# A change to a kernel

A Trainium2 kernel in raw Bass. Each change is traced through the code before it is run; then its result is given, and at the end why.

## The inputs

From the reference program:

~~~python
D_MODEL = 1024
BATCH = 1
SEQ = 256
DEPTH = 1
N_META = 16
EPS = 1e-6
SB_HEADS = 8
SB_HEAD_DIM = D_MODEL // 16
SB_WIDTH = SB_HEADS * SB_HEAD_DIM
SB_BLOCK = 128
GLA_HEADS = 4
GLA_DV = D_MODEL // 8
GLA_DK = GLA_DV // 2
GLA_WIDTH = GLA_HEADS * GLA_DV
GLA_KW = GLA_HEADS * GLA_DK
GLA_GATE_RANK = 16
GLA_TAU = 16.0
GLA_CHUNK = 64
MIX_WIDTH = SB_WIDTH + GLA_WIDTH
IN_SPLITS = [SB_WIDTH, SB_WIDTH, SB_WIDTH, GLA_KW, GLA_KW, GLA_WIDTH, GLA_WIDTH, GLA_GATE_RANK]
IN_COLS = sum(IN_SPLITS)
PEER_HEADS = 8
PEER_NKEYS = 128
PEER_TOPK = 16
PEER_QDIM = 128
PEER_HALF = PEER_QDIM // 2
N_EXPERTS = PEER_NKEYS * PEER_NKEYS
PEER_BLOCK = 256
N_HEADS = 8
HEAD_DIM = 128
ATTN_WIDTH = N_HEADS * HEAD_DIM
N_IDX_HEADS = 8
IDX_DIM = 64
TOPK_MAX = 256
CONV_WIDTH = D_MODEL
CONV_K = 3
D_FF = ((8 * D_MODEL // 3 + 255) // 256) * 256
Q_BLOCK = 128
IDX_SCALE = (N_IDX_HEADS ** -0.5) * (IDX_DIM ** -0.5)
PROJ_WIDTH = int(sum(_PROJ_SIZES))
_drawn_inputs = setup_inputs
def setup_inputs(seed=0):
    out = dict(first_inputs(seed))
    for name, value in second_inputs(seed + 1).items():
        if name != "x":
            out[name + "_2"] = value
    return out
def setup_inputs(seed=0):
    import zlib
    import numpy as np
    out = dict(_drawn_inputs(seed))
    spreads = {}
    factors = {'norm_ffn_g_2': 4.068, 'norm_final_g_2': 2.824}
    for name, (base, spread) in spreads.items():
        noise = np.random.default_rng([zlib.crc32(name.encode()), seed]).standard_normal(out[name].shape)
        drawn = base * np.exp(spread * noise) if base else spread * noise
        out[name] = __import__('jax').numpy.asarray(drawn.astype(out[name].dtype))
    for name, factor in factors.items():
        out[name] = (out[name] * factor).astype(out[name].dtype)
    return out
~~~

## The kernel

This version passes the check below. Parts that the changes do not touch are left out, as marked.

~~~python
import math
from contextlib import ExitStack
import numpy as np
import concourse.bass as bass
from concourse import mybir
F32 = mybir.dt.float32
F32R = mybir.dt.float32r
BF16 = mybir.dt.bfloat16
U32 = mybir.dt.uint32
ALU = mybir.AluOpType
ACT = mybir.ActivationFunctionType
AX = mybir.AxisListType
P = 128
D = 1024
C = D // P
META = 16
REAL = 256
T = META + REAL
# ... lines 19 to 29 left out
ROW = 2 * D
# ... lines 31 to 38 left out
D_FF = ((8 * D // 3 + 255) // 256) * 256
FF = D_FF // P
NEG = -(2.0 ** 100)
TAKEN = -(2.0 ** 127)
COLS = 128
BLOCK = 1024
RING = 4
LEAD = 2
def stages():
    counts = [("w_in_features", 16), ("w_in_values", 8), ("w_out", 8), ("w_peer_q", 8),
              ("w_in_2_features", 44),
              ("w_in_2_values", 8), ("w_in_2_gates", 16), ("w_conv_out_2", 8), ("w_attn_out_2", 8), ("w_out_2", 8),
              ("w_gate_up_2", 2 * D_FF // COLS), ("w_down_2", D_FF // COLS)]
# ... lines 52 to 56 left out
FIRST, COUNT, BLOCKS = stages()
# ... lines 58 to 67 left out
TILE0 = {}
_at = 0
for _name, _n in (("w_in_features", 16), ("w_in_values", 12), ("w_out", 8), ("w_peer_q", 8),
                  ("w_in_2_features", 44), ("w_in_2_values", 12),
                  ("w_in_2_gates", 16), ("w_conv_out_2", 8), ("w_attn_out_2", 8), ("w_out_2", 8), ("w_gate_up_2", 2 * FF)):
    TILE0[_name] = _at
    _at += _n
BANKS = 4
TILES = _at
BANK = [g % 2 if g < TILE0["w_out"] else g % BANKS for g in range(TILES)]
ORD = [BANK[:g].count(BANK[g]) for g in range(TILES)]
BEFORE = [[BANK[:g].count(bank) for bank in range(BANKS)] for g in range(TILES + 1)]
# ... lines 80 to 86 left out
def build(nc, stream, rows_dram, small_dram, keys_dram, kiwi_dram, gain_dram, x_dram, gain_rows_dram, meta_2_dram, out_dram):
    with ExitStack() as ctx:
        def sb(name, shape, dt=F32):
            return ctx.enter_context(nc.sbuf_tensor(name, shape, dt))
        def sem(name):
            return ctx.enter_context(nc.semaphore(name))
        ps = ctx.enter_context(nc.psum_tensor("ps", [P, 8, 512], F32))
        work = sb("work", [P, NKEYS * REAL])
        ring = sb("ring", [P, RING, BLOCK])
# ... lines 96 to 103 stand in the diff
        zeros = sb("zeros", [P, P])
        ident = sb("ident", [P, P])
        iota = sb("iota", [P, NKEYS])
        gain_rows = sb("gain_rows", [P, 2 * D])
        gain_f, gain_mix = gain_rows[:, 0:D], gain_rows[:, D:2 * D]
        meta_tok = sb("meta_tok", [META, D])
        x_meta_parts = sb("x_meta_parts", [P, C * PAIR], F32R)
        x_meta = x_meta_parts[:, :].rearrange("p (c r m) -> p c r m", c=C, r=2)
        spare = sb("spare", [P, 2 * T])
# ... lines 113 to 115 left out
        x_parts = {n: (tokens_of(x_hi, n), tokens_of(x_lo, n)) for n in (T, REAL)}
# ... lines 117 to 122 left out
        def carve(sizes, offsets=None):
            at, parts = 0, {}
            for name, n in sizes:
                parts[name] = work[:, at:at + n]
                if offsets is not None:
                    offsets[name] = at
                at += n
            assert at <= NKEYS * REAL, at
            return parts
        W = 3 * P
        one = carve([("feat", 16 * T), ("ones_t", T), ("vtok", 3 * D), ("kbd", 4 * P), ("vbd", 512),
# ... lines 134 to 161 left out
        sqh, rh = one["ke"], one["qall"][:, 0:2 * D].rearrange("p (k n) -> p k n", k=2)
# ... lines 163 to 171 left out
        for name, n in (("qp", PH * REAL), ("sc", CHAINS * 2 * NKEYS), ("v", 2 * TOPK), ("cand", SPREAD),
# ... lines 173 to 176 left out
                        ("diag", DIAGS * P), ("product", 2 * D), ("scaled", D), ("normed", D), ("stats", 24)):
# ... lines 178 to 184 left out
        two = carve([("feat2", 60 * T), ("v2", 3 * D), ("kidup", T), ("wi", 16), ("score", 2 * T),
# ... lines 186 to 189 left out
        feat2 = two["feat2"].rearrange("p (n t) -> p n t", n=60)
        v2 = two["v2"].rearrange("p (k n) -> p k n", k=3)
        score = two["score"].rearrange("p (t n) -> p t n", t=2)
        rel = two["rel"].rearrange("p (t n) -> p t n", t=2)
        selb = two["selb"].rearrange("p (t n) -> p t n", t=2)
        lm = two["lm"].rearrange("p (t n) -> p t n", t=2)
        pr = two["pr"].rearrange("p (t n) -> p t n", t=2)
        pT = two["pT"].rearrange("p (t n) -> p t n", t=2)
        ya = two["ya"].rearrange("p (c t) -> p c t", c=C)
# ... lines 199 to 207 stand in the diff
        sq_late = work[:, NKEYS * REAL - C * T:]
        landed = [sem(f"landed{i}") for i in range(RING)]
        block_begun, w_hi_ready, w_lo_ready = sem("block_begun"), sem("w_hi_ready"), sem("w_lo_ready")
        x_hi_ready, x_lo_ready = sem("x_hi_ready"), sem("x_lo_ready")
        keys_landed, kiwi_landed = sem("keys_landed"), sem("kiwi_landed")
        x_landed = [sem(f"x_landed{i}") for i in range(4)]
        small_landed, stored = sem("small_landed"), sem("stored")
        zeroed, consts = sem("zeroed"), sem("consts")
        vec_step, act_step, pool_step = sem("vec_step"), sem("act_step"), sem("pool_step")
        tile_ready = sem("tile_ready")
        tile_taken = [sem(f"tile_taken{i}") for i in range(BANKS)]
        squares_ready, folded, sum_ready, root_ready, normed = (
            sem(n) for n in ("squares_ready", "folded", "sum_ready", "root_ready", "normed"))
        glr_ready, glr_taken, gate_logits_ready, gate_biased, gate_soft = (
            sem(n) for n in ("glr_ready", "glr_taken", "gate_logits_ready", "gate_biased",
                             "gate_soft"))
        kbd_ready, z0_ready, z_ready, z_taken, soft_ready, sp_ready, s_ready, d_ready, a_ready = (
            sem(n) for n in ("kbd_ready", "z0_ready", "z_ready", "z_taken", "soft_ready", "sp_ready",
                             "s_ready", "d_ready", "a_ready"))
        vbd_ready, sb_out_ready, sb_mixed, pe_used_sp = (
            sem(n) for n in ("vbd_ready", "sb_out_ready", "sb_mixed", "pe_used_sp"))
        z0_taken, q_zeroed = sem("z0_taken"), sem("q_zeroed")
        k_wide, wide_ready, wide_taken, mix_hi, mix_lo = (
            sem(n) for n in ("k_wide", "wide_ready", "wide_taken", "mix_hi", "mix_lo"))
        head_sq, head_sum, head_logged, head_rooted = (
            sem(n) for n in ("head_sq", "head_sum", "head_logged", "head_rooted"))
        q_exp_in, q_exp, q_decayed, k_exp, k_decayed, k_used = (
            sem(n) for n in ("q_exp_in", "q_exp", "q_decayed", "k_exp", "k_decayed", "k_used"))
        gla_masked, gla_out_ready, silu_ready, gla_mixed = (
            sem(n) for n in ("gla_masked", "gla_out_ready", "silu_ready", "gla_mixed"))
        residual, meta_values_ready = sem("residual"), sem("meta_values_ready")
        key_scores_ready, key_scores_taken, tops_shifted, tops_exp, experts_chosen, gates_ready = (
            sem(n) for n in ("key_scores_ready", "key_scores_taken", "tops_shifted", "tops_exp",
                             "experts_chosen", "gates_ready"))
        row_landed = [sem(f"row_landed{i}") for i in range(ROWS)]
        row_used, dotted, diag_ready, x_turned = (
            sem(n) for n in ("row_used", "dotted", "diag_ready", "x_turned"))
        gains_landed = sem("gains_landed")
        tok_scaled, tok_rooted, tok_kept, tok_normed, tok_turned, kept_turned, tok_squared = (
            sem(n) for n in ("tok_scaled", "tok_rooted", "tok_kept", "tok_normed", "tok_turned", "kept_turned", "tok_squared"))
        early_hi, early_lo, xn_copied = sem("early_hi"), sem("early_lo"), sem("xn_copied")
        meta_hi, meta_lo = sem("meta_hi"), sem("meta_lo")
        kiwi_ready, kiwi_taken, idx_ready, idx_taken = (
            sem(n) for n in ("kiwi_ready", "kiwi_taken", "idx_ready", "idx_taken"))
        logits_ready, masked_ready, probs_ready, probs_scaled, probs_turned, turned_taken = (
            sem(n) for n in ("logits_ready", "masked_ready", "probs_ready", "probs_scaled",
                             "probs_turned", "turned_taken"))
        attn_ready, attn_taken, conv_ready, sigmoid_ready, conv_gated, mixed_ready = (
# ... lines 256 to 261 stand in the diff
        X_CONV, X_ATTN, X_MIXED, X_FFN = X_MIX + 1, X_MIX + 2, X_MIX + 3, X_MIX + 4
        HIDDEN0 = 2 * (X_FFN + 1)
        def split_hi(act, b, turn=None):
            if b >= BLOCKS:
                return
            t, k = (0, b % RING) if turn is None else (turn, b % RING)
            act.wait_ge(landed[k], t * 16 + 16 * (b // RING + 1))
            if turn is not None or b >= RING:
                act.wait_ge(block_begun, t * RING + (b - RING + 2))
            nc.scalar.activation(w_hi[:, k, :], ring[:, k, :], ACT.Copy).then_inc(w_hi_ready, 1)
        def split_lo(dve, b, turn=None):
            if b >= BLOCKS:
                return
            t, k = (0, b % RING) if turn is None else (turn, b % RING)
            dve.wait_ge(w_hi_ready, t * RING + (b + 1))
            nc.vector.tensor_tensor(w_lo[:, k, :], ring[:, k, :], w_hi[:, k, :].bitcast(F32),
                                    ALU.subtract).then_inc(w_lo_ready, 1)
        def operand_hi(act, n, src, ready, value, each=1, halves=(0, 1)):
            tokens = src.shape[2]
            for half in halves:
                if ready is not None:
                    act.wait_ge(ready, value + each * half)
                c = slice(4 * half, 4 * half + 4)
                nc.scalar.activation(x_parts[tokens][0][:, c, :], src[:, c, :], ACT.Copy).then_inc(x_hi_ready, 1)
        def operand_lo(dve, n, src, halves=(0, 1)):
            tokens = src.shape[2]
            for half in halves:
                dve.wait_ge(x_hi_ready, 2 * n + half + 1)
                c = slice(4 * half, 4 * half + 4)
                nc.vector.tensor_tensor(x_parts[tokens][1][:, c, :], src[:, c, :],
                                        x_parts[tokens][0][:, c, :].bitcast(F32),
                                        ALU.subtract).then_inc(x_lo_ready, 1)
        def bank_is_free(eng, g, turn=None):
            if turn is not None:
                eng.wait_ge(tile_taken[BANK[g]], turn + ORD[g])
            elif ORD[g]:
                eng.wait_ge(tile_taken[BANK[g]], ORD[g])
        def tile_is_taken(eng, g):
            eng.wait_ge(tile_taken[BANK[g]], ORD[g] + 1)
        def tiles_are_taken(eng, g):
            for bank in range(BANKS):
                if BEFORE[g][bank]:
                    eng.wait_ge(tile_taken[bank], BEFORE[g][bank])
        def norm_bank(k):
            return 2 if k == 2 else 7
        def bank_of(g):
            return ps[:, BANK[g], :]
        block = ctx.enter_context(nc.Block())
        @block.sync
        def _(sp):
# ... lines 312 to 320 left out
            with sp.Fori(1, BLOCKS // RING) as i:
# ... lines 322 to 327 left out
            for n in range(4):
                sp.wait_ge(out_ready, n + 1)
                part = slice(512 * n, 512 * n + 512)
                sp.dma_start(out_dram[:, part], ffa["out"][:, part]).then_inc(stored, 16)
            sp.wait_ge(stored, 64)
        @block.gpsimd
        def _(pool):
# ... lines 335 to 385 left out
            for n in range(C):
                tile_is_taken(pool, TILE0["w_conv_out_2"] + n)
                g.tensor_tensor(yco[:, n, :], yco[:, n, :], feat2[:, GB + n, META:],
# ... lines 389 to 391 left out
        @block.tensor
        def _(pe):
            mm = nc.tensor.matmul
            def norm(k, tokens):
                pe.wait_ge(folded, k + 1)
                mm(ps[:, norm_bank(k), 0:tokens], ones[:, 0:P], var[:, 0:tokens], start=True,
                   stop=True).then_inc(sum_ready, 1)
            def parts_ready(b, turn=0):
                pe.wait_ge(w_lo_ready, turn * RING + (b + 1))
            def column_block(b, g, tokens, turn=0, tile_turn=None, owed=False, operand=None, skip=0):
                parts_ready(b, turn)
                bank_is_free(pe, g, tile_turn)
                k, (xh, xl), out = b % RING, x_parts[tokens], bank_of(g)[:, 0:tokens - skip]
                products = [(c, part) for c in range(C) for part in ("hh", "hl")] + [(c, "lh") for c in range(C)]
                if operand is not None:
                    products = [(c, part) for part in ("hh", "lh", "hl") for c in range(C)]
                for n, (c, part) in enumerate(products):
                    w = w_lo if part == "lh" else w_hi
                    x = xl if part == "hl" else xh
                    if operand is not None and c % 4 == 0 and part != "lh":
                        pe.wait_ge(x_hi_ready if part == "hh" else x_lo_ready, 2 * operand + c // 4 + 1)
                    last = mm(out, w[:, k, c * P:(c + 1) * P], x[:, c, skip:], start=n == 0, stop=n == 3 * C - 1)
# ... lines 414 to 430 stand in the diff
                pe.wait_ge(meta_hi, layer)
                pe.wait_ge(meta_lo, layer)
                for n in range(COUNT[name] // 2):
                    b, g = FIRST[name] + 2 * n, TILE0[name] + 3 * n
                    k = b % RING
                    parts_ready(b + 1)
                    for j in range(3):
                        bank_is_free(pe, g + j)
                        out = bank_of(g + j)[:, 0:2 * COLS].rearrange("p (k n) -> p k n", k=2)
                        at = META + (j - 1) * P
                        for c in range(C):
                            hi = w_hi[:, k:k + 2, c * P:(c + 1) * P]
                            lo = w_lo[:, k:k + 2, c * P:(c + 1) * P]
                            if j == 0:
                                i = mm(out[0:PAIR], x_meta[:, c, :, :], hi, start=c == 0, stop=False)
                                if c == 0:
                                    i.then_inc(block_begun, 1)
                                last = mm(out[0:PAIR], x_meta[:, c, :, :], lo, start=False, stop=c == C - 1)
                                if c == 0 and n:
                                    last.then_inc(block_begun, 1)
                                continue
                            mm(out, xh[:, c, at:at + P], hi, start=c == 0, stop=False)
                            mm(out, xh[:, c, at:at + P], lo, start=False, stop=False)
                            last = mm(out, xl[:, c, at:at + P], hi, start=False, stop=c == C - 1)
                        last.then_inc(tile_ready, 1)
                        if between is not None:
# ... lines 457 to 465 left out
            def feature_block(n):
                column_block(n, n, T, operand=0 if n == 0 else None, skip=FEAT_SKIP[n])
# ... lines 468 to 509 left out
            def suffix_sums(h):
                pe.wait_ge(sp_ready, h + 1)
                if h < 8:
# ... lines 513 to 518 left out
                    mm(ps[:, 7, P:2 * P], ones[:, 0:P], s[:, 2 * P:W], start=False, stop=True,
                       skip_group_check=True).then_inc(s_ready, 1)
# ... lines 521 to 527 left out
            def meta_values(half):
                tile_is_taken(pe, TILE0["w_in_values"] + (6, 9)[half])
# ... lines 530 to 599 left out
            b0, g0 = FIRST["w_out"], TILE0["w_out"]
            mh, ml = x_parts[REAL]
            def mix_pass(k, step):
# ... lines 603 to 606 left out
                for c in ((4, 5, 6, 7), (0, 1), (2, 3))[step]:
                    for w, x in ((w_hi, mh), (w_hi, ml), (w_lo, mh)):
                        last = mm(out, w[:, slot, c * P:(c + 1) * P], x[:, c, :], start=step == 0 and first is None,
                                  stop=step == 2 and c == 3 and w is w_lo)
                        if step == 0 and k == 0 and c == 4 and w is w_hi:
                            last.then_inc(block_begun, 1)
                        first = last if first is None else first
                if step == 2:
                    if k:
                        first.then_inc(block_begun, 1)
                    last.then_inc(tile_ready, 1)
# ... lines 618 to 647 left out
            b0, g0 = FIRST["w_peer_q"], TILE0["w_peer_q"]
# ... lines 649 to 658 left out
            def open_rows(t):
                for c in range(C):
                    mm(ps[:, Y_BANK[t] + c // 4, P * (c % 4):P * (c % 4) + P],
                       res[:, c, META + P * t:META + P * t + P], ident[:, :], start=c % 4 == 0, stop=False,
                       skip_group_check=True)
# ... lines 664 to 704 left out
            def open_sums(chunks):
                for c in chunks:
                    tile_is_taken(pe, TILE0["w_out_2"] + c)
                    for t in range(2):
                        mm(ps[:, 4 + 2 * t + c // 4, P * (c % 4):P * (c % 4) + P],
                           res[:, c, META + P * t:META + P * t + P], ident[:, :], start=c % 4 == 0, stop=True,
                           skip_group_check=True)
            def row_tile(b, t, turn=0, n=0):
                parts_ready(b, turn)
                pe.wait_ge(x_lo_ready, turn * RING + (n + 1))
# ... lines 715 to 717 left out
                for x, w in ((x_hi, w_hi), (x_hi, w_lo), (x_lo, w_hi)):
                    for j in range(2):
                        last = mm(ps[:, 4 + 2 * t + j, :], x[:, at:at + P], w[:, k, 512 * j:512 * j + 512],
                                  start=False, stop=True, skip_group_check=True)
                        first = last if first is None else first
# ... lines 723 to 727 left out
            b0, g0 = FIRST["w_in_2_features"], TILE0["w_in_2_features"]
            for n in range(4):
                column_block(b0 + n, g0 + n, T, operand=X_MIX if n == 0 else None, skip=SKIP_2[n])
# ... lines 731 to 743 left out
            for n in range(16):
                t, h = n // 8, n % 8
                if n % 2 == 0:
                    column_block(b0 + 4 + n // 2, g0 + 4 + n // 2, T, skip=SKIP_2[4 + n // 2])
                if n == 0:
                    tiles_are_taken(pe, g0 + 4)
# ... lines 750 to 754 left out
                mm(ps[:, 4 + n % 2, 0:seen], feat2[rows, QI + h // 2, META + P * t:META + P * t + P],
                   two["kidup"][rows, 0:seen], start=True, stop=True).then_inc(idx_ready, 1)
            for n in range(3, 11, 2):
                with pe.Fori(n, n + 2) as i:
                    for k in range(RING):
                        column_block(b0 + k, g0 + k, T, i, i, skip=SKIP_2[n * RING])
            value_blocks("w_in_2_values")
            def attention_scores(n):
# ... lines 763 to 766 left out
                mm(ps[:, 4, 0:seen], feat2[:, QF + h, META + P * t:META + P * t + P],
                   feat2[:, KF + h, 0:seen], start=True, stop=True).then_inc(logits_ready, 1)
# ... lines 769 to 788 left out
                for c in range(t + 1):
                    last = mm(o, v2[:, 1 + c, cols], pT[:, n % 2, P * (c + 1):P * (c + 2)], start=False,
                              stop=c == t)
                last.then_inc(attn_ready, 1)
            b0, g0 = FIRST["w_in_2_gates"], TILE0["w_in_2_gates"]
            pe.wait_ge(idx_taken, 16)
# ... lines 795 to 801 stand in the diff
                if n == 0:
                    tiles_are_taken(pe, g0)
                if n >= 2:
                    attention_values(n - 2)
                if 1 <= n < 17:
                    attention_turn(n - 1)
                if n < 15:
                    attention_scores(n + 1)
            for n in range(2, 8):
                column_block(FIRST["w_conv_out_2"] + n, TILE0["w_conv_out_2"] + n, REAL)
            columns("w_attn_out_2", REAL, X_ATTN)
            columns("w_out_2", REAL, X_MIXED)
# ... lines 814 to 820 stand in the diff
                    first, _ = row_tile(b0 + k, 0, i, HIDDEN0 + k)
                    first.then_inc(block_begun, 1)
                    row_tile(b0 + k, 1, i, HIDDEN0 + k)
            for t in range(2):
                for k in range(turns * RING, FF):
                    _, last = row_tile(b0 + k, t, 0, HIDDEN0 + k)
                last.then_inc(down_ready, 1)
        @block.scalar
        def _(act):
# ... lines 830 to 838 left out
            def root(k):
# ... lines 840 to 842 left out
                link(a(rstd[:, 0:n], ps[:, norm_bank(k), 0:n], ACT.Ln, scale=1.0 / D, bias=eps[:, 0:1]))
                a(rstd[:, 0:n], rstd[:, 0:n], ACT.Exp, scale=-0.5).then_inc(root_ready, 1)
            def take(g, out, tokens, turn=0, rows=P):
                act.wait_ge(tile_ready, turn + g + 1)
                a(out, bank_of(g)[0:rows, 0:tokens], ACT.Copy).then_inc(tile_taken[BANK[g]], 1)
            def ahead(b, turn=None):
                split_hi(act, b + LEAD, turn)
            def value_tiles(name, out):
                for n in range(COUNT[name] // 2):
                    ahead(FIRST[name] + 2 * n)
                    ahead(FIRST[name] + 2 * n + 1)
                    for j in range(n % 2, 3, 2):
                        rows = P if j else PAIR
                        take(TILE0[name] + 3 * n + j, out[0:rows, j, 2 * COLS * n:2 * COLS * (n + 1)], 2 * COLS, rows=rows)
# ... lines 857 to 863 left out
            def take_feature(n):
                take(n, feat[:, FEAT_AT[n], FEAT_SKIP[n]:], T - FEAT_SKIP[n])
# ... lines 866 to 941 left out
            def mixed_hi(c, ready, at):
                act.wait_ge(ready, at)
                a(x_parts[REAL][0][:, c, :], mix[:, c, :], ACT.Copy).then_inc(mix_hi, 1)
            for s in range(16):
# ... lines 946 to 962 left out
                if s == 12:
                    head_squares(two_banks(sqh), ps[:, 2:4, :], gla_out_ready, 1)
                    tiles_are_taken(act, 16)
                    a(sil, feat[:, 12:16, META:], ACT.Silu).then_inc(silu_ready, 1)
# ... lines 967 to 970 left out
            act.wait_ge(tile_ready, TILE0["w_out"])
# ... lines 972 to 1036 left out
            def turned_part(half, tokens):
                n = tokens.stop - tokens.start
# ... lines 1039 to 1041 left out
            def part_hi(at, half, tokens, signal):
                src, c = turned_part(half, tokens)
                act.wait_ge(tok_turned, at)
                a(x_parts[T][0][:, c, tokens], src, ACT.Copy).then_inc(signal, 1)
            def part_copy(half, tokens, signal, at):
                act.wait_ge(signal, at)
                src, c = turned_part(half, tokens)
                a(xn_late[:, c, tokens], src, ACT.Copy).then_inc(xn_copied, 1)
# ... lines 1050 to 1083 left out
            for half in range(2):
                part_hi(4 + half, half, slice(META + P, T), x_hi_ready)
            b0, g0 = FIRST["w_in_2_features"], TILE0["w_in_2_features"]
            ahead(b0)
            for half in range(2):
                part_copy(half, slice(META + P, T), x_lo_ready, 2 * X_MIX + half + 1)
# ... lines 1090 to 1092 left out
            for n in range(4):
                if n > 1:
                    ahead(b0 + n)
                take(g0 + n, feat2[:, n, SKIP_2[n]:], T - SKIP_2[n])
# ... lines 1097 to 1100 left out
            for n in range(4, 12):
                if n > 4:
                    ahead(b0 + n)
                take(g0 + n, feat2[:, n, SKIP_2[n]:], T - SKIP_2[n])
            for n in range(3, 11, 2):
                with act.Fori(n, n + 2) as i:
                    for k in range(RING):
                        ahead(b0 + k, i)
                        skip = SKIP_2[n * RING]
                        take(g0 + k, feat2[:, i * RING + k, skip:], T - skip, i * RING)
# ... lines 1111 to 1130 left out
                a(ya[:, 4 * q:4 * q + 4, P * t:P * t + P],
                  ps[:, 6 + n % 2, :].rearrange("p (h m) -> p h m", h=4), ACT.Copy).then_inc(attn_taken, 1)
            for n in range(18):
                if n < 16:
                    ahead(FIRST["w_in_2_gates"] + n)
                else:
# ... lines 1137 to 1143 stand in the diff
                if n > 15:
                    take(TILE0["w_conv_out_2"] + n - 16, yco[:, n - 16, :], REAL)
                if 1 <= n < 17:
                    turned(n - 1)
                if n >= 2 and (n - 2) % 4 == 3:
                    outputs((n - 2) // 4)
            for n in range(2, 8):
# ... lines 1151 to 1156 stand in the diff
            for n in range(8):
                ahead(FIRST["w_attn_out_2"] + n)
            act.wait_ge(tile_ready, TILE0["w_out_2"])
            operand_hi(act, X_MIXED, ya, mixed_ready, 1)
            for n in range(8):
                ahead(FIRST["w_out_2"] + n)
                if n % 2:
                    tile_is_taken(act, TILE0["w_out_2"] + n - 1)
                    tile_is_taken(act, TILE0["w_out_2"] + n)
                    square(res[:, :, META:], sq_r, n // 2)
            root(2)
            operand_hi(act, X_FFN, tokens_of(sq_late, REAL), normed, 2 * 2 + 1)
            b0, g0 = FIRST["w_gate_up_2"], TILE0["w_gate_up_2"]
            def gate_tiles(turn=None):
                t = 0 if turn is None else turn
                for k in range(RING):
# ... lines 1173 to 1182 stand in the diff
                gate_tiles(i)
            def row_operand(src, b, turn=None):
                ahead(b, turn)
# ... lines 1186 to 1191 stand in the diff
                for k in range(RING):
                    row_operand(hidden[:, i * RING + k, :], b0 + k, i)
            for n in range(FF // RING * RING, FF):
                row_operand(hidden[:, n, :], b0 + n)
            for t in range(2):
                act.wait_ge(down_ready, t + 1)
                a(final_sq[:, t, :, :], ps[:, 4 + 2 * t:6 + 2 * t, :], ACT.Square,
                  accum_out=final_sum[:, t:t + 1]).then_inc(final_step, 1)
                act.wait_ge(final_step, 2 * t + 1)
                a(final_rstd[:, t:t + 1], final_sum[:, t:t + 1], ACT.Ln, scale=1.0 / D,
# ... lines 1202 to 1204 left out
        @block.vector
        def _(dve):
# ... lines 1207 to 1212 left out
            tt, ts, stt = v.tensor_tensor, v.tensor_scalar, v.scalar_tensor_tensor
            def fold(k, sq, piece):
                n = T if k == 0 else REAL
                dve.wait_ge(squares_ready, 4 * k + piece + 1)
                if piece:
                    link(tt(sq[:, 0:2, :], sq[:, 0:2, :], sq[:, 2 * piece:2 * piece + 2, :], ALU.add))
                if piece == 3:
                    tt(var[:, 0:n], sq[:, 0, :], sq[:, 1, :], ALU.add).then_inc(folded, 1)
                    dve.wait_ge(folded, k + 1)
            def norm(k, src, gain, dst, sq=None):
                n = T if k == 0 else REAL
                at = SMALL[gain][0]
                for piece in range(4):
                    if sq is not None:
                        fold(k, sq, piece)
                for half in range(2):
                    c = slice(4 * half, 4 * half + 4)
                    link(tt(dst[:, c, :], src[:, c, :], small[:, at + 4 * half:at + 4 * half + 4].unsqueeze(2)
                            .broadcast_to([P, 4, n]), ALU.mult))
                dve.wait_ge(root_ready, k + 1)
                for half in range(2):
                    c = slice(4 * half, 4 * half + 4)
                    tt(dst[:, c, :], dst[:, c, :], rstd[:, 0:n].unsqueeze(1).broadcast_to([P, 4, n]),
                       ALU.mult).then_inc(normed, 1)
            def take(g, out, tokens, turn=0, rows=P):
                dve.wait_ge(tile_ready, turn + g + 1)
                v.tensor_copy(out, bank_of(g)[0:rows, 0:tokens]).then_inc(tile_taken[BANK[g]], 1)
            def ahead(b, turn=None):
                split_lo(dve, b + LEAD, turn)
            def value_tiles(name, out):
                for n in range(COUNT[name] // 2):
                    ahead(FIRST[name] + 2 * n)
                    ahead(FIRST[name] + 2 * n + 1)
                    for j in range(1 - n % 2, 3, 2):
                        rows = P if j else PAIR
                        take(TILE0[name] + 3 * n + j, out[0:rows, j, 2 * COLS * n:2 * COLS * (n + 1)], 2 * COLS, rows=rows)
# ... lines 1249 to 1257 left out
            tt(x_meta[:, :, 1, :], tokens_of(sq1, T)[:, :, 0:META], x_meta[:, :, 0, :].bitcast(F32),
               ALU.subtract).then_inc(meta_lo, 1)
            ahead(-1)
            def take_feature(n):
                take(n, feat[:, FEAT_AT[n], FEAT_SKIP[n]:], T - FEAT_SKIP[n])
            def gate_bias():
                dve.wait_ge(gate_logits_ready, 1)
                bg = SMALL["b_gate"][0]
                for j in range(2):
                    ts(gx[:, j, :], ps[:, 4 + j, 0:T], small[:, bg + j:bg + j + 1], None,
                       ALU.add).then_inc(gate_biased, 1)
            def cumulate():
                dve.wait_ge(gate_soft, 1)
                link(stt(gx, gx, 0.0, gl, ALU.min, ALU.subtract))
                for j in range(2):
                    link(v.tensor_tensor_scan(gl[:, j, :], one["ones_t"], gx[:, j, :], 0.0, ALU.mult, ALU.add))
                link(ts(bcum, gl, 1.0 / GLA_TAU, None, ALU.mult))
                ts(nbc, bcum[:, :, META - 1:META + P:P], -1.0, None, ALU.mult)
                for j in range(2):
                    grp = bcum[:, j, META:].rearrange("p (i s) -> p i s", s=SUB)
                    link(tt(dq[:, j, :].rearrange("p (i s) -> p i s", s=SUB), grp,
                            grp[:, :, SUB // 2 - 1:SUB // 2].broadcast_to([P, SUBS, SUB]), ALU.subtract))
                ts(dq, dq, -CLAMP, CLAMP, ALU.max, ALU.min).then_inc(q_exp_in, 1)
            def decayed_queries():
# ... lines 1282 to 1293 left out
                for r in (1, 0):
                    tt(km[:, :, r, :], km[:, :, 0, :], feat[:, 10:12, 0:META], ALU.mult).then_inc(k_wide, 1)
                tt(kx, kx, feat[:, 10:12, META:META + P], ALU.mult).then_inc(k_wide, 1)
# ... lines 1297 to 1336 left out
            def scaled(n):
                if n < 8:
                    dve.wait_ge(z_ready, n + 1)
                    stt(zm[:, n, :], ps[:, 5, 0:W], SB_DIM ** -0.5, one["hide"], ALU.mult,
                        ALU.add).then_inc(z_taken, 1)
# ... lines 1342 to 1344 left out
            def softplus(n, cols):
# ... lines 1346 to 1348 left out
                stt(sp_[:, n % 2, 0:cols], zm[:, n, 0:cols], 0.0, soft[:, n % 2, 0:cols], ALU.max,
                    ALU.add).then_inc(sp_ready, 1)
            def log_weight(n, cols):
                dve.wait_ge(s_ready, n + 1)
                bank = 4 if n == 8 else 7
                tt(zm[:, n, 0:cols], zm[:, n, 0:cols], ps[:, bank, 0:cols], ALU.subtract).then_inc(d_ready, 1)
            def meta_value_blocks(half):
                cols = slice(256 * half, 256 * half + 256)
                dve.wait_ge(meta_values_ready, half + 1)
                tt(one["vbd"][:, cols], ps[:, 5, cols], one["bdm"][:, cols], ALU.mult).then_inc(vbd_ready, 1)
# ... lines 1359 to 1416 left out
            def add_tiles(name, norm_id, sq, done=0):
                for n in range(8):
# ... lines 1419 to 1421 left out
                    dve.wait_ge(tile_ready, g + 1)
                    tt(res[:, n, META:], res[:, n, META:], bank_of(g)[:, 0:REAL], ALU.add).then_inc(
# ... lines 1424 to 1447 left out
            def route_step(c, step):
# ... lines 1449 to 1501 left out
                else:
                    stt(expert[:, TOPK * c:TOPK * c + TOPK], R["i1"], float(NKEYS), R["i2"], ALU.mult,
                        ALU.add).then_inc(experts_chosen, 1)
# ... lines 1505 to 1560 left out
            def part_lo(half, tokens, ready, at, signal):
# ... lines 1562 to 1566 left out
                tt(x_parts[T][1][:, c, tokens], src, x_parts[T][0][:, c, tokens].bitcast(F32),
# ... lines 1568 to 1572 left out
            for n in range(SLOTS):
# ... lines 1574 to 1601 left out
                elif k == 34:
                    dve.wait_ge(meta_hi, 2)
                    tt(x_meta[:, :, 1, :], xn_late[:, :, 0:META], x_meta[:, :, 0, :].bitcast(F32),
# ... lines 1605 to 1608 left out
            b0, g0 = FIRST["w_in_2_features"], TILE0["w_in_2_features"]
            for half in range(2):
                part_lo(half, slice(META + P, T), x_hi_ready, 2 * X_MIX + half + 1, x_lo_ready)
# ... lines 1612 to 1620 left out
            for t in range(2):
                seen = META + P * (t + 1)
                for h in range(IDX_HEADS):
# ... lines 1624 to 1631 left out
                    if h:
                        link(tt(score[:, t, 0:seen], score[:, t, 0:seen], out, ALU.add))
                part = score[:, t, P * t:seen]
                link(tt(part, part, two["vis"], ALU.add))
            top8 = two["top8"]
            b = b0 + 12
            for t in range(2):
# ... lines 1639 to 1649 left out
                link(tt(part, part, two["vis"], ALU.add))
            at = SMALL["conv"][0]
            u = feat2[:, CU:CU + 8, :]
            for c in range(C):
                ahead(b)
                b += 1
                if c == 0:
                    tiles_are_taken(dve, g0 + CB + 8)
                w = [small[:, at + C * k + c:at + C * k + c + 1] for k in range(CONV_K)]
                link(tt(u[:, c, SKIP_2[CU]:], u[:, c, SKIP_2[CU]:], feat2[:, CC + c, SKIP_2[CU]:], ALU.mult))
                link(ts(yc[:, c, :], u[:, c, META:], w[2], None, ALU.mult))
                for k in (1, 0):
                    off = META - (CONV_K - 1) + k
                    link(stt(yc[:, c, :], u[:, c, off:off + REAL], w[k], yc[:, c, :], ALU.mult, ALU.add))
                i = tt(yc[:, c, :], yc[:, c, :], feat2[:, CB + c, META:], ALU.mult)
                link(i) if c < C - 1 else i.then_inc(conv_ready, 1)
# ... lines 1666 to 1671 stand in the diff
                seen = META + P * (t + 1)
                dve.wait_ge(logits_ready, n + 1)
                if n >= 2:
                    dve.wait_ge(probs_ready, n - 1)
                m = lm[:, n % 2, 0:seen]
                link(stt(m, ps[:, 4, 0:seen], HEAD_DIM ** -0.5, selb[:, t, 0:seen], ALU.mult, ALU.add))
                link(v.tensor_reduce(stat[:, n:n + 1], m, AX.X, ALU.max))
# ... lines 1679 to 1681 left out
                dve.wait_ge(probs_ready, n + 1)
                link(v.reciprocal(stat[:, 48 + n:49 + n], stat[:, 32 + n:33 + n]))
                link(ts(pr[:, n % 2, 0:META], pr[:, n % 2, META:PAIR], stat[:, 48 + n:49 + n], None, ALU.mult))
                m = pr[:, n % 2, META:META + seen]
                ts(m, m, stat[:, 48 + n:49 + n], None, ALU.mult).then_inc(probs_scaled, 1)
            mask_logits(0)
# ... lines 1688 to 1693 stand in the diff
            for n in range(8):
                ahead(FIRST["w_conv_out_2"] + n)
            operand_lo(dve, X_ATTN, ya)
            dve.wait_ge(sigmoid_ready, 1)
            for n in range(8):
                ahead(FIRST["w_attn_out_2"] + n)
                g = TILE0["w_attn_out_2"] + n
                dve.wait_ge(tile_ready, g + 1)
                gated = tt(yc[:, n, :], bank_of(g)[:, 0:REAL], feat2[:, GA + n, META:], ALU.mult)
                gated.then_inc(tile_taken[BANK[g]], 1)
                dve.wait_ge(tile_taken[BANK[g]], ORD[g] + 1)
                dve.wait_ge(conv_gated, n + 1)
                i = tt(ya[:, n, :], yc[:, n, :], yco[:, n, :], ALU.add)
                if n % 4 == 3:
                    i.then_inc(mixed_ready, 1)
            operand_lo(dve, X_MIXED, ya)
            add_tiles("w_out_2", 2, tokens_of(sq_late, REAL))
# ... lines 1711 to 1725 stand in the diff
                part = slice(k * REAL, (k + 1) * REAL)
                tt(x_lo[:, part], src, x_hi[:, part].bitcast(F32), ALU.subtract).then_inc(x_lo_ready, 1)
                ahead(b, turn)
            b0 = FIRST["w_down_2"]
            with dve.Fori(0, FF // RING) as i:
                for k in range(RING):
                    row_operand(hidden[:, i * RING + k, :], HIDDEN0 + k, b0 + k, i)
            for n in range(FF // RING * RING, FF):
                row_operand(hidden[:, n, :], HIDDEN0 + n, b0 + n)
            dve.wait_ge(gain_landed, 16)
            for t in range(2):
                dve.wait_ge(final_rooted, t + 1)
                for j in range(2):
                    part = slice(512 * j, 512 * j + 512)
                    stt(out_tok[:, t, part], ps[:, 4 + 2 * t + j, :], final_rstd[:, t:t + 1], ffa["gain"][:, part],
# ... lines 1741 to 1746 left out
def kernel(**inputs):
# ... lines 1748 to 1755 left out
    gate = a["w_gate_2"][0].reshape(D, FF // 2, 1, 2 * COLS)
    up = a["w_up_2"][0].reshape(D, FF // 2, 1, 2 * COLS)
    gate_up = np.concatenate([gate, up], axis=2).reshape(D, 2 * D_FF)
    stream = np.concatenate([
# ... lines 1760 to 1766 left out
        columns_to_blocks(a["w_conv_out_2"][0]),
# ... lines 1768 to 1787 left out
    tokens = np.concatenate([a["meta_tokens"], a["x"][0]])
    arrays = {"stream": stream, "rows": np.concatenate([a["expert_u"][0], a["expert_v"][0]], axis=1), "small": np.ascontiguousarray(small),
              "keys": np.ascontiguousarray(keys.reshape(P, -1)),
              "kiwi": np.ascontiguousarray(features(np.concatenate([ki, ki, wi], axis=1))),
              "gain": np.ascontiguousarray(np.broadcast_to(a["norm_final_g_2"], (P, D))),
              "gain_rows": np.ascontiguousarray(np.broadcast_to(
                  np.concatenate([a["norm_f_g"], a["norm_mix_g_2"][0]]), (P, 2 * D))),
              "meta_2": a["meta_tokens_2"],
              "tokens": np.ascontiguousarray(features(tokens.T))}
# ... lines 1797 to 1800 left out
    build(nc, dram["stream"], dram["rows"], dram["small"], dram["keys"], dram["kiwi"], dram["gain"], dram["tokens"], dram["gain_rows"], dram["meta_2"], out)
    r = run_bass_kernel_spmd(nc, [{f"in_{k}": v for k, v in arrays.items()}], core_ids=[0])
    got = r.results[0]["out_dram"]
    return np.ascontiguousarray(got.reshape(P, 2, D).transpose(1, 0, 2)).reshape(1, REAL, D)
~~~

## The check

Each version is built for the chip and then run in the instruction-level simulator with its race detector on. The run must end, and the outputs must be finite and agree with the reference within bounds. A version can fail by a data race, a semaphore race, a deadlock, NaN or inf, wrong values, a read of memory that it has not written, or a refusal by the build. The simulator fills memory that was never written with NaN and refuses most reads of bytes that still belong to an earlier tile.

## Change 1, to the kernel above

~~~diff
--- before.py
+++ after.py
@@ -96,8 +96,8 @@
         res = sb("res", [P, C, T])
         w_hi = sb("w_hi", [P, RING, BLOCK], F32R)
         w_lo = sb("w_lo", [P, RING, BLOCK], F32R)
-        x_hi = sb("x_hi", [P, C * T], F32R)
-        x_lo = sb("x_lo", [P, C * T], F32R)
+        x_pair = sb("x_pair", [P, 2, C * T], F32R)
+        x_hi, x_lo = x_pair[:, 0, :], x_pair[:, 1, :]
         small = sb("small", [P, SMALL_COLS])
         ones = sb("ones", [P, P])
         eps = sb("eps", [P, 1])
@@ -199,9 +199,10 @@
         yc = two["yc"].rearrange("p (c t) -> p c t", c=C)
         yco = two["yco"].rearrange("p (c t) -> p c t", c=C)
         QI, CU, CC, CB, KF, QF, GA, GB = 0, *range(4, 60, 8)
-        ffa = carve([("ffa", FF * REAL), ("sg", 2 * REAL), ("out", 2 * D), ("gain", D), ("final_sq", 2 * D), ("final", 4)])
+        ffa = carve([("ffa", FF * REAL), ("sg", 2 * REAL), ("up", 2 * REAL), ("out", 2 * D), ("gain", D), ("final_sq", 2 * D), ("final", 4)])
         hidden = ffa["ffa"].rearrange("p (n t) -> p n t", n=FF)
         sg = ffa["sg"].rearrange("p (n t) -> p n t", n=2)
+        up = ffa["up"].rearrange("p (n t) -> p n t", n=2)
         out_tok = ffa["out"].rearrange("p (t n) -> p t n", t=2)
         final_sq = ffa["final_sq"].rearrange("p (t j n) -> p t j n", t=2, j=2)
         final_sum, final_rstd = ffa["final"][:, 0:2], ffa["final"][:, 2:4]
@@ -256,6 +257,7 @@
             sem(n) for n in ("attn_ready", "attn_taken", "conv_ready", "sigmoid_ready", "conv_gated",
                              "mixed_ready"))
         vis_ready = sem("vis_ready")
+        gate_silu, hidden_ready = sem("gate_silu"), sem("hidden_ready")
         gain_landed, down_ready, final_step, final_rooted, out_ready = (
             sem(n) for n in ("gain_landed", "down_ready", "final_step", "final_rooted", "out_ready"))
         X_MIX = 2
@@ -414,17 +416,35 @@
                     if n == 0 or n == 1 and owed:
                         last.then_inc(block_begun, 1)
                 last.then_inc(tile_ready, 1)
-            def columns(name, tokens, operand, owed=False):
+            def paired_block(b, g, tokens, turn=0, tile_turn=None, owed=False, operand=None, skip=0):
+                parts_ready(b, turn)
+                bank_is_free(pe, g, tile_turn)
+                k, out = b % RING, bank_of(g)
+                xh, pair = x_parts[tokens][0], x_pair[:, :, 0:C * tokens].rearrange("p r (c t) -> p r c t", c=C)
+                for c in range(C):
+                    if operand is not None and c % 4 == 0:
+                        pe.wait_ge(x_hi_ready, 2 * operand + c // 4 + 1)
+                        pe.wait_ge(x_lo_ready, 2 * operand + c // 4 + 1)
+                    last = mm(out, w_hi[:, k, c * P:(c + 1) * P], pair[:, :, c, skip:], start=c == 0, stop=False,
+                              skip_group_check=True)
+                    if c == 0:
+                        last.then_inc(block_begun, 1)
+                    last = mm(out[:, REAL:2 * REAL], w_lo[:, k, c * P:(c + 1) * P], xh[:, c, skip:], start=False,
+                              stop=c == C - 1, skip_group_check=True)
+                    if c == 0 and owed:
+                        last.then_inc(block_begun, 1)
+                last.then_inc(tile_ready, 1)
+            def columns(name, tokens, operand, owed=False, block=column_block):
                 b0, g0, n = FIRST[name], TILE0[name], COUNT[name]
                 looped = n // RING if n > 4 * RING else 0
                 if looped:
                     for k in range(RING):
-                        column_block(b0 + k, g0 + k, tokens, operand=operand if k == 0 else None)
+                        block(b0 + k, g0 + k, tokens, operand=operand if k == 0 else None)
                     with pe.Fori(1, looped) as i:
                         for k in range(RING):
-                            column_block(b0 + k, g0 + k, tokens, i, i)
+                            block(b0 + k, g0 + k, tokens, i, i)
                 for k in range(looped * RING, n):
-                    column_block(b0 + k, g0 + k, tokens, owed=owed and k == 0, operand=operand if k == 0 else None)
+                    block(b0 + k, g0 + k, tokens, owed=owed and k == 0, operand=operand if k == 0 else None)
             def value_blocks(name, between=None):
                 xh, xl = x_parts[T]
                 layer = 1 if name == "w_in_values" else 2
@@ -795,7 +815,7 @@
             attention_scores(0)
             for n in range(18):
                 if n < 16:
-                    column_block(b0 + n, g0 + n, T, owed=n == 0, skip=META)
+                    paired_block(b0 + n, g0 + n, T, owed=n == 0, skip=META)
                 else:
                     column_block(FIRST["w_conv_out_2"] + n - 16, TILE0["w_conv_out_2"] + n - 16, REAL,
                                  operand=X_CONV if n == 16 else None)
@@ -814,7 +834,7 @@
             open_sums(range(0, 6))
             norm(2, REAL)
             open_sums(range(6, 8))
-            columns("w_gate_up_2", REAL, X_FFN)
+            columns("w_gate_up_2", REAL, X_FFN, block=paired_block)
             b0, turns = FIRST["w_down_2"], FF // RING
             with pe.Fori(0, turns) as i:
                 for k in range(RING):
@@ -1137,7 +1157,6 @@
                     ahead(FIRST["w_conv_out_2"] + n - 16)
                 if n < 16:
                     probs(n)
-                    take(TILE0["w_in_2_gates"] + n, feat2[:, GA + n, META:], REAL)
                 if n == 15:
                     act.wait_ge(conv_ready, 1)
                     operand_hi(act, X_CONV, yc, None, 0)
@@ -1151,6 +1170,7 @@
                 ahead(FIRST["w_conv_out_2"] + n)
                 take(TILE0["w_conv_out_2"] + n, yco[:, n, :], REAL)
                 if n == 2:
+                    tiles_are_taken(act, TILE0["w_conv_out_2"])
                     a(feat2[:, GA:GA + 16, META:], feat2[:, GA:GA + 16, META:], ACT.Sigmoid).then_inc(sigmoid_ready, 1)
             tiles_are_taken(act, TILE0["w_attn_out_2"])
             operand_hi(act, X_ATTN, ya, None, 0)
@@ -1173,10 +1193,8 @@
                     ahead(b0 + k, t)
                     if k < 2:
                         g = g0 + k
-                        act.wait_ge(tile_ready, t * RING + (g + 1))
-                        if turn is not None:
-                            act.wait_ge(tile_taken[BANK[g + 2]], t + ORD[g + 2])
-                        a(sg[:, k, :], bank_of(g)[:, 0:REAL], ACT.Silu).then_inc(tile_taken[BANK[g]], 1)
+                        act.wait_ge(tile_taken[BANK[g]], t + (ORD[g] + 1))
+                        a(sg[:, k, :], sg[:, k, :], ACT.Silu).then_inc(gate_silu, 1)
             act.dma_start(ffa["gain"], gain_dram).then_inc(gain_landed, 16)
             gate_tiles()
             with act.Fori(1, FF // 2) as i:
@@ -1186,6 +1204,7 @@
                 k = b % RING
                 a(x_hi[:, k * REAL:(k + 1) * REAL], src, ACT.Copy).then_inc(x_hi_ready, 1)
             tiles_are_taken(act, g0 + 2 * FF)
+            act.wait_ge(hidden_ready, FF)
             nc.scalar.preload_act_table_set("natural_log_exp_and_others")
             b0 = FIRST["w_down_2"]
             with act.Fori(0, FF // RING) as i:
@@ -1666,6 +1685,9 @@
             for n in range(b, b0 + COUNT["w_in_2_features"]):
                 ahead(n)
             value_tiles("w_in_2_values", v2)
+            def take_pair(g, out, turn=0):
+                dve.wait_ge(tile_ready, turn + g + 1)
+                return v.tensor_reduce(out, bank_of(g).rearrange("p (r t) -> p t r", r=2), AX.X, ALU.add)
             stat = two["stat"]
             def mask_logits(n):
                 t = n // 8
@@ -1688,6 +1710,8 @@
             for n in range(16):
                 ahead(FIRST["w_in_2_gates"] + n)
                 scale_probs(n)
+                take_pair(TILE0["w_in_2_gates"] + n, feat2[:, GA + n, META:]).then_inc(
+                    tile_taken[BANK[TILE0["w_in_2_gates"] + n]], 1)
                 if n < 15:
                     mask_logits(n + 1)
             operand_lo(dve, X_CONV, yc)
@@ -1711,15 +1735,23 @@
             norm(2, res[:, :, META:], "norm_ffn", tokens_of(sq_late, REAL))
             operand_lo(dve, X_FFN, tokens_of(sq_late, REAL))
             b0, g0 = FIRST["w_gate_up_2"], TILE0["w_gate_up_2"]
-            with dve.Fori(0, FF // 2) as i:
+            def hidden_tiles(turn=None):
+                i = 0 if turn is None else turn
                 for k in range(RING):
                     ahead(b0 + k, i)
-                    if k > 1:
-                        g = g0 + k
-                        dve.wait_ge(tile_taken[BANK[g - 2]], i + (ORD[g - 2] + 1))
-                        dve.wait_ge(tile_ready, i * RING + (g + 1))
-                        tt(hidden[:, i * 2 + (k - 2), :], bank_of(g)[:, 0:REAL], sg[:, k - 2, :],
-                           ALU.mult).then_inc(tile_taken[BANK[g]], 1)
+                    g = g0 + k
+                    if k < 2:
+                        if turn is not None:
+                            dve.wait_ge(hidden_ready, i * 2 + (k - 1))
+                        take_pair(g, sg[:, k, :], i * RING).then_inc(tile_taken[BANK[g]], 1)
+                        continue
+                    take_pair(g, up[:, k - 2, :], i * RING).then_inc(tile_taken[BANK[g]], 1)
+                    dve.wait_ge(tile_taken[BANK[g]], i + (ORD[g] + 1))
+                    dve.wait_ge(gate_silu, i * 2 + (k - 1))
+                    tt(hidden[:, i * 2 + (k - 2), :], up[:, k - 2, :], sg[:, k - 2, :], ALU.mult).then_inc(hidden_ready, 1)
+            hidden_tiles()
+            with dve.Fori(1, FF // 2) as i:
+                hidden_tiles(i)
             def row_operand(src, n, b, turn=None):
                 k, t = b % RING, 0 if turn is None else turn
                 dve.wait_ge(x_hi_ready, t * RING + (n + 1))
~~~

### Trace

1. The hunks in order.
 - `x_hi`, `x_lo` become halves of one `x_pair` of [P, 2, C*T], F32R; total bytes unchanged.
 - `ffa` gains `up`, 512 words, which shifts `out`, `gain`, `final_sq` and `final`.
 - New semaphores `gate_silu` and `hidden_ready`.
 - New `paired_block`; `columns` takes a `block` argument.
 - The 16 gate tiles and `w_gate_up_2` use `paired_block` (banks 0 to 3, all 512 columns).
 - ACT loses the gate `take` and gains `tiles_are_taken` before the Sigmoid.
 - ACT `gate_tiles` runs Silu in place on `sg` and increments `gate_silu`.
 - ACT waits `hidden_ready` for FF before the down projection.
 - DVE gains `take_pair`, used in the gate loop and in `hidden_tiles`, with turn 0 peeled.

2. Arithmetic of `paired_block`. The first product writes `out` with moving `pair[:, :, c, skip:]`. For gates T=272 and skip=16 give 2*256=512 columns; for gate_up REAL=256 gives 512. That is exactly one 2 KiB bank. Columns 0:256 hold hi*hi and columns 256:512 hold w_hi*x_lo; the second product adds w_lo*x_hi into 256:512. The Trainium skill (PSUM) says that the starting matmul clears the bank's bits and sets those of the columns it writes, so later products add. `take_pair` sums the two halves, which restores all three products. `out` is written as [P,512] against a moving [P,2,256]; counts match, and the printed lines do not show the builder objecting.

3. `take_pair` operands: DVE reads one PSUM tensor viewed as [P, 256, 2] and writes fp32 SBUF [P, 256], reducing the innermost axis. This is legal for the engine.

4. `block_begun`: one increment at c=0, one more when owed, both from in-order matmuls. This matches `column_block`'s n==0 and n==1. The ring refill of `w_hi` and `w_lo` still sees the same counts.

5. Space and overlap of `ffa`. 22*256=5632, `sg` to 6144, `up` to 6656, `out` to 8704, `gain` to 9728, `final_sq` to 11776, `final` to 11780. `work` has 32768 words and `sq_late` starts at 30592. GA begins at 44*272=11968, beyond 11780. `up` and the shifted parts lie over feature rows 22 to 43, used by the convolution and attention, both over before the second output projection. Nothing live is hit.

6. Gate_up handshake, turn 0. DVE reduces tile 0 into `sg[0]` and increments `tile_taken`; ACT waits `t + (ORD[g] + 1)`, runs Silu, `gate_silu`=1. Tile 1 likewise gives 2. DVE k=2 reduces into `up[0]`, waits its own `tile_taken`, then `gate_silu` >= 1, multiplies, `hidden_ready`=1; k=3 needs 2. Turn 1: k=0 waits hidden_ready >= 1, k=1 waits >= 2, so `sg` and `up` are free. Turn 5: waits 9 and 10, with 10 produced by turn 4. Turn 10: waits 19 and 20, final count 22=FF, which ACT awaits before reading `hidden`. Could the chain lock? PE needs only the earlier tile in each bank taken, and DVE gives that without any later PE tile. It closes.

7. Gate loop progress. DVE at n waits probs_ready through `scale_probs(n)`, then tile n. PE computes tile n before `attention_scores(n+1)`, which feeds `mask_logits(n+1)`. Tile n needs only tile n-4 taken. No cycle appears.

8. Sigmoid on `feat2[:, GA:GA+16]` now reads DVE-written rows. `tiles_are_taken(act, TILE0["w_conv_out_2"])` covers all 16 takes through the four bank counts. Conv tiles can raise those counts only after the gate tile in the same bank was taken, since PE waits `ORD[g]`. Ordered.

9. What else did the removed ACT `take` bring? It held `act.wait_ge(tile_ready, turn + g + 1)`. At n=15 that was the wait for gate tile 15, directly ahead of `operand_hi(act, X_CONV, yc, None, 0)`. That call writes `x_parts[REAL][0]`, words 0 to 2047 of `x_hi`. Gate tile 15 reads `pair[:, :, c, META:]` and `xh[:, c, META:]` from T-spaced parts of the same `x_hi`; c=0 alone reads words 16 to 271. Is there another edge from PE's tile 15 to this write?

10. The candidates on ACT at n=15:
 - `ahead(FIRST["w_in_2_gates"] + 15)` splits block F+17 and waits `block_begun` >= F+17-4+2 = F+15. That is the start of block F+14, so tile 15 (block F+15) need not have started.
 - `probs(15)` depends on `mask_logits(15)`, issued on DVE in trip 14 after `take_pair` of tile 14 and `logits_ready` >= 16. That logit comes from `attention_scores(15)` in PE trip 14, before tile 15. The body of `probs` is left out, but `pr[:, 1, :]` was last used by attention 13, turned in PE trip 14.
 - `conv_ready` is signalled by DVE before the value tiles.
 - `operand_hi` is passed `ready` None and adds no wait.
 - `turned(14)`, whose PE side follows tile 15, stands after `operand_hi` in ACT's queue.
 None reaches tile 15.

11. The reverse direction: PE tile 15 waits `w_lo_ready` for block F+15 and tile 11 taken, neither signalled after the ACT copy. So PE's reads and ACT's write of `x_hi` are unordered both ways. DVE's new take of tile 15 orders `operand_lo(dve, X_CONV, yc)` for `x_lo`, but nothing carries this to ACT.

12. Comparable points elsewhere. X_ATTN's operand follows `tiles_are_taken(act, TILE0["w_attn_out_2"])`. The first down `row_operand` follows `tiles_are_taken(act, g0 + 2 * FF)`. Both are guarded; only X_CONV lost its guard.

13. Weighing. The arithmetic, counters and layout hold. The removed take was the printed order between gate tile 15's matmuls and ACT's overwrite of `x_hi`, and no remaining printed wait replaces it. The forecast is a data race on `x_hi` in SBUF; a builder objection to the two-dimensional output against the three-dimensional moving operand is a lesser possibility.

Verdict before the run: it fails with a data race (chance of passing: 9 in 100).

### Result

The version failed with a data race.

~~~text
RaceCondition: Single-core race (core 0)
WRITE(x_pair) without proper synchronization with prior op READ(x_pair) which is PE instruction #3458, but this WRITE is only synchronized with PE instructions through #3456.
Prior Instruction I-5066 :  PE Matmult out=[dt.float32@ps_set+1792:[[4096, 128], [1, 256]]] in=[dt.float32r@x_pair_set+16:[[4352, 128], [1, 256]], dt.float32r@w_lo_set+3072:[[4096, 128], [1, 128]]] start_tensor_calc=False stop_tensor_calc=False tile_size=(128, 128) tile_position=(0, 0) 
Current Instruction I-9005 : ACT Activation wait:S[conv_ready]>=1 out=[dt.float32r@x_pair_set:[[4352, 128], [1, 1024]]] in=[dt.float32@work_set+25472:[[32768, 128], [1, 1024]], 0, 1, 0] func=ActivationFunctionType.Copy  update:S[x_hi_ready]++1
~~~

## Trying a fix

Steps 9 to 11 found this. Matmult I-5066, #3458, reads `x_pair` from word 16 with `w_lo` from 3072: gate tile 15, c=0. Copy I-9005 overwrites words 0 to 1023 behind `conv_ready` alone. ACT needs a `tile_ready` wait covering tile 15; the DVE take can stay.

~~~diff
--- before.py
+++ after.py
@@ -1160,4 +1160,5 @@
                 if n == 15:
                     act.wait_ge(conv_ready, 1)
+                    act.wait_ge(tile_ready, TILE0["w_conv_out_2"])
                     operand_hi(act, X_CONV, yc, None, 0)
                 if n > 15:
~~~

`TILE0["w_conv_out_2"]` is the number of tiles through gate tile 15, so its last matmul ends before either half of `x_hi` is copied. Conv tile 0 needs that copy, so no later increment can race the wait. Tile 15 depends only on ACT work from earlier trips, as it did behind the removed take, so no cycle arises. The remaining risk is a fault in the gate_up handshake or in a left-out line that the first race hid. Chance of passing: 85 in 100.

The patched version passed the check.

The run confirms that the added wait clears the race and that no other fault shows in the gate_up handshake; the patched version was not run on a chip. It is a cure: the wait is met by tile 15's last matmul, so the copy again follows all its reads of `x_hi`, without waiting for DVE's reduction. No part of the change is given up. `X_ATTN` and the down projection keep their own waits, and the printed lines show no other place to mend.

## Why change 1 failed

The Trainium skill's architecture page gives the rule: engines run in parallel, and unsynced access to the same memory is a hazard. Before the change, the `act.wait_ge(tile_ready, turn + g + 1)` inside ACT's gate `take` protected `x_hi`, with value 100+15+1 = 116 at n=15. The drain moved to DVE, and its wait went with it. On a chip, tile 15 could multiply by `yc` values; that was not run.

The trace in hindsight. Steps 9 to 11 decided it, and they hold. Step 10 partly rested on the left-out body of `probs`; the message settles that doubt, since it orders the copy only through a PE instruction before the reported read. The build doubt of steps 2 and 13 is settled too: the build accepted the operand shapes. The patched version's pass found no fault in the counters and layout of steps 4 to 8. The word "only" in steps 6 and 7 was too strong: PE also waits for `w_lo_ready` in `parts_ready`, as step 11 has it. The pass shows that this wait closes no cycle.

To carry over. When an instruction and its wait, such as a PSUM drain, move from one engine to another, list what the old engine does after it and check whether the wait also ordered any of those later reads or writes, here the overwrite of `x_hi` after the last gate tile.
